# A change to a kernel

A Trainium2 kernel in raw Bass. Each change is traced through the code before it is run; then its result is given, and at the end why.

## The inputs

From the reference program:

~~~python
D_MODEL = 1024
BATCH = 1
SEQ = 256
DEPTH = 4
CHUNK = 64
N_MIXERS = 3
HEAD_DIM = 64
N_HEADS = D_MODEL // HEAD_DIM
D_FF = -(-8 * D_MODEL // (3 * 256)) * 256
RMS_EPS = 1e-6
ROPE_THETA = 10000.0
RW_DECAY_LORA = max(32, int(round(1.8 * D_MODEL ** 0.5 / 32)) * 32)
RW_AAA_LORA = max(32, int(round(1.8 * D_MODEL ** 0.5 / 32)) * 32)
RW_MV_LORA = max(32, int(round(1.3 * D_MODEL ** 0.5 / 32)) * 32)
RW_GATE_LORA = max(32, int(round(0.6 * D_MODEL ** 0.8 / 32)) * 32)
RW_GN_EPS = HEAD_DIM * 1e-5
SB_QBLOCK = 128
DS_TOPK_MAX = 256
DS_IDX_HEADS = 8
DS_IDX_DIM = 64
DS_QBLOCK = CHUNK
DS_IN_WIDTH = 3 * D_MODEL + DS_IDX_HEADS * DS_IDX_DIM + DS_IDX_DIM + DS_IDX_HEADS
N_RWKV = (DEPTH + 2) // 3
N_SB = (DEPTH + 1) // 3
N_DSA = DEPTH // 3
DEPTH_2 = 2
N_HEADS_A = 8
N_HEADS_B = 8
D_A = N_HEADS_A * HEAD_DIM
D_B = N_HEADS_B * HEAD_DIM
D_MIX = D_A + D_B
D_IN = 4 * D_A + 4 * D_B
DILATED_PATTERNS = ((128, 1), (512, 4), (2048, 16))
MOBA_BLOCK = 256
def setup_inputs(seed=0):
    out = dict(first_inputs(seed))
    for name, value in second_inputs(seed + 1).items():
        if name != "x":
            out[name + "_2"] = value
    return out
def setup_inputs(seed=0):
    import zlib
    import numpy as np
    out = dict(_drawn_inputs(seed))
    spreads = {}
    factors = {'norm_mix': 2.905,
     'norm_ffn': 3.805,
     'rw_w1': 8.0,
     'rw_w2': 8.0,
     'rw_a0': 3.064,
     'rw_v0': 8.0,
     'rw_v1': 3.494,
     'rw_v2': 3.455,
     'rw_k_k': 5.496,
     'rw_k_a': 3.096,
     'rw_ln_w': 7.155,
     'rw_ln_b': 6.515,
     'ds_q_norm': 8.0,
     'ds_k_norm': 8.0,
     'pre_norm_gain_2': 3.163,
     'post_norm_gain_2': 19.067,
     'b_ada_2': 3.278}
    for name, (base, spread) in spreads.items():
        noise = np.random.default_rng([zlib.crc32(name.encode()), seed]).standard_normal(out[name].shape)
        drawn = base * np.exp(spread * noise) if base else spread * noise
        out[name] = jnp.asarray(drawn.astype(out[name].dtype))
    for name, factor in factors.items():
        out[name] = (out[name] * factor).astype(out[name].dtype)
    return out
~~~

## The kernel

This version passes the check below. Parts that the changes do not touch are left out, as marked.

~~~python
from contextlib import ExitStack
import numpy as np
import concourse.bass as bass
from concourse import mybir
ALU = mybir.AluOpType
ACT = mybir.ActivationFunctionType
F32 = mybir.dt.float32
F32R = mybir.dt.float32r
I32 = mybir.dt.int32
AX_X = mybir.AxisListType.X
P = 128
D = 1024
S = 256
KD = D // P
FF = 2816
HD = 64
EPS = 1e-6
GN_EPS = HD * 1e-5
NEG = -1e30
GONE = -3e38
RAW = 3
# ... lines 22 to 24 left out
LEVELS = (2, 4, 8, 16, 32)
def const_table():
# ... lines 27 to 50 left out
    R = np.zeros((P, P))
    R[src, i] = sign
    add("rot1", R)
    r = HD // 4 // 2
    R = np.zeros((P, P))
# ... lines 56 to 76 left out
    k2 = np.arange(S)[None, :]
# ... lines 78 to 84 left out
    off, at = {}, 0
# ... lines 86 to 88 left out
    return np.ascontiguousarray(np.concatenate([a for _, a in parts], 1)), off, kept
class Book:
# ... lines 91 to 94 left out
    def up(self, name, *keys):
        self.n[name] += 1
        for k in keys:
            self.value[name, k] = self.n[name]
        return self.sems[name], 1
    def now(self, name):
        return self.sems[name], self.n[name]
    def mark(self, name, key):
        self.value[name, key] = self.n[name]
    def at(self, name, key):
        return self.sems[name], 1 if self.rehearsal else self.value[name, key]
# ... lines 106 to 108 left out
def build(nc, A, out_ap, OFF, NCONST):
    ctx = ExitStack()
    with ctx:
        def sb(name, shape, dt=F32):
            return ctx.enter_context(nc.sbuf_tensor(name, shape, dt))
        def sem(name):
            return ctx.enter_context(nc.semaphore(name))
        X = sb("X", [P, KD, S])
# ... lines 117 to 121 left out
        BUF = {}
# ... lines 123 to 130 left out
        lor = sb("lor", [P, S])
        wc = sb("wc", [P, KD, 4])
# ... lines 133 to 138 stand in the diff
        PS2 = [ctx.enter_context(nc.psum_tensor(f"ps{i}", [P, 2, 512], F32)) for i in range(4)]
        PSB = [PS2[i // 2][:, i % 2, :] for i in range(8)]
        book = Book({n: sem(f"s_{n}") for n in ("unit", "mm", "hi", "act", "lo", "dve", "pool")})
        up, at, mark = book.up, book.at, book.mark
        s_raw = [sem(f"s_raw{i}") for i in range(RAW)]
# ... lines 144 to 146 left out
        s_down, s_tail, s_lora_up, s_v2 = (sem(f"s_{n}") for n in ("down", "tail", "lora_up", "v2"))
        def C(name, a=0, b=None):
            o, n = OFF[name]
            return CT[:, o + a:o + (n if b is None else b)]
        def bc8(name):
            return C(name).unsqueeze(1).to_broadcast([P, 8, HD])
        def FM(i):
            return BUF[i][:, :].rearrange("p (k t) -> p k t", k=KD)
        def TM(i):
            return BUF[i][:, :].rearrange("p (j c) -> p j c", j=2)
        def two(ap):
            return ap.rearrange("p (k t) -> p k t", k=2)
        def q8(ap):
            return ap.rearrange("p (q t) -> p q t", q=8)
        def GR(i):
            return BUF[i][:, :].rearrange("p (j r q t) -> p j r q t", j=2, r=2, q=8)
# ... lines 163 to 165 left out
        def side(m, g):
            return CROSSED[m][2 * g[0] + g[1]]
        def stays(m, g):
            return side(m, g) == side(2 * m, g)
        def pairs_at(m):
            if m in (4, 16):
                return ((0, 0), (0, 1)), ((1, 0), (1, 1))
            return ((0, 0), (1, 0)), ((0, 1), (1, 1))
        def now_by(m, g):
            return "dve" if m == 1 or stays(m, g) else "act"
        def product_by(m, g):
# ... lines 177 to 179 left out
        def pair(t, g):
# ... lines 181 to 195 left out
        plan, first_piece = [], {}
        def plan_w(w, c0, count, kt=KD):
            v = wview(w)
            for g in range(count):
                for k0 in range(0, kt, 8):
                    kn = min(8, kt - k0)
# ... lines 202 to 249 left out
        for j_, (split, kn, pieces) in enumerate(plan):
# ... lines 251 to 258 left out
        def PS(*key):
            return PSB[bank_of[key]]
        def bank(e, key, *free):
            i = cur["bank"] % 8
            cur["bank"] += 1
            for ev in bank_free.get(i, ()):
                e.wait_ge(*at(*ev))
            bank_free[i], bank_of[key] = free, i
            return PSB[i]
# ... lines 268 to 294 left out
        def halves(u):
            kn = units[u][2]
# ... lines 297 to 300 left out
                e.wait_ge(book.sems["lo"], u + 1)
# ... lines 302 to 317 left out
                e.wait_ge(book.sems["lo"], u + 1)
# ... lines 319 to 332 left out
                e.wait_ge(book.sems["lo"], u + 1)
# ... lines 334 to 351 left out
        def hi(e, count=2):
            for u in range(cur["hi"], min(cur["hi"] + count, len(units))):
                j, k0, kn = units[u]
                e.wait_ge(s_raw[j % RAW], landed[j])
                if u >= UNITS:
                    e.wait_ge(book.sems["unit"], u - UNITS + 1)
                e.activation(wh[:, u % UNITS, 0:kn * 256], raw[:, j % RAW, k0 * 256:(k0 + kn) * 256], ACT.Copy).then_inc(*up("hi"))
                cur["hi"] = u + 1
        def lo(e, count=2):
            for u in range(cur["lo"], min(cur["lo"] + count, len(units))):
                j, k0, kn = units[u]
                e.wait_ge(book.sems["hi"], u + 1)
                e.wait_ge(s_raw[j % RAW], landed[j])
                if u >= UNITS:
                    e.wait_ge(book.sems["unit"], u - UNITS + 1)
                e.tensor_tensor(wl[:, u % UNITS, 0:kn * 256], raw[:, j % RAW, k0 * 256:(k0 + kn) * 256],
                                wh[:, u % UNITS, 0:kn * 256].bitcast(F32), ALU.subtract).then_inc(*up("lo"))
                cur["lo"] = u + 1
# ... lines 370 to 377 left out
        def v2(name):
# ... lines 379 to 388 left out
        for nm in ("ds_q_norm", "ds_k_norm"):
# ... lines 390 to 392 left out
            for hh in range(2):
                row_loads[2].append((rows[2][r:r + 1, hh * 64:hh * 64 + 64], A[nm]))
        nc_all = 256 + n_rows[2]
        pos_i = BUF[12][:, 1536:1536 + S].bitcast(I32)
        xin = TM(0)
# ... lines 398 to 404 stand in the diff
        cos2, sin2 = rope_keep[:, 0, :], rope_keep[:, 1, :]
        rb = rstd[:, :].unsqueeze(1).to_broadcast([P, 2, S])
        SQ = FM(8)
        edec = float(np.exp(-0.5))
# ... lines 409 to 411 left out
        def ada_load(e, i):
            w = wview(A["w_ada_2"][i // 12])[:, :, (i % 12) * 256:(i % 12) * 256 + 256]
# ... lines 414 to 420 stand in the diff
        def load_tail(e, n):
            e.dma_start(tail[:, :, 0:32], wview(A["rw_g1"][n])[:, :, 128:160]).then_inc(s_tail, 16)
            if n:
                e.dma_start(tail[:, :, 32:64], wview(A["rw_v1"][0])).then_inc(s_tail, 16)
# ... lines 425 to 430 left out
        def sync_program(e):
# ... lines 432 to 435 left out
            tables = {first_piece["sb"] + 3: ("sb", BUF[12][:, 0:768], "sbm", 768),
                      first_piece["ds"] + 3: ("ds", BUF[9][:, 0:512], "cos1", 512),
                      first_piece["hy", 0] + 3: (("hy", 0), BUF[9][:, 0:768], "dil", 768),
                      first_piece["hy", 1] + 3: (("hy", 1), BUF[9][:, 0:768], "dil", 768)}
            for j in range(len(plan)):
                if j == 1:
                    load_up(e, 0)
# ... lines 443 to 448 stand in the diff
                    for engine in ("mm", "unit", "act", "dve", "pool"):
                        e.wait_ge(*at(engine, ("ffn", 0)))
                    e.dma_start(pos_i, A["positions_2"].to_broadcast([P, S])).then_inc(s_pos, 16)
                if j == first_piece["ffn", 2] + RAW + 3:
# ... lines 453 to 455 left out
                    load_tail(e, 1)
# ... lines 457 to 465 stand in the diff
                        e.wait_ge(*at(engine, ("tables", stage)))
                    o = OFF[name][0]
                    e.dma_start(dst, A["const"][:, o:o + width]).then_inc(s_tab, 16)
# ... lines 469 to 485 left out
                        e.wait_ge(book.sems["lo"], last_unit[j - RAW] + 1)
# ... lines 487 to 572 left out
        def pe_to_tm(e, key, src, j):
            for g in range(2):
                o = bank(e, (*key, g), ("act", (*key, g)))
                for u in range(4):
# ... lines 577 to 583 stand in the diff
                src = parts_of(*((HH, HL), (XH, XL))[p])
                fm_block(e, ("full", n, m, g), KD, src, [[("dve", ("xml", n, m, k // 2))] for k in range(KD)] if g == 0 else None,
                         ("dve", ("vmix", n, g)) if n and m == 2 else ("act", ("full", n, m, g)))
# ... lines 587 to 590 left out
            for g in range(4):
                o = bank(e, ("w2", n, g), ("act", ("w2", n, g)))
                q = bank(e, ("a2", n, g), ("act", ("a2", n, g)))
                for m in range(2):
                    c = slice(g * 256 + m * P, g * 256 + m * P + P)
                    i = e.matmul(o[:, m * S:(m + 1) * S], lora_up[0:64, c], lor[0:64, :], start=True, stop=True, skip_group_check=True)
                    if m:
# ... lines 598 to 636 stand in the diff
                        for par in range(2):
                            i = e.matmul(os[par][half(b), p_ * HD:p_ * HD + HD], L[half(par), p_, tk], Rr[half(par), p_, tk],
                                         start=True, stop=True, skip_group_check=True)
                            if p_ == 7 and b == 1:
                                i.then_inc(*up("mm", (kind, n, j, par)))
# ... lines 642 to 653 left out
            groups = [(j, par) for j in range(2) for par in range(2)]
            def quarters(key, m, pair, side_in, side_out, L, Rr, by):
                os = [bank(e, (key, n, m, *g), (by(m, g), (key, n, m, *g))) for g in pair]
                for p_ in range(8):
                    for b in range(2):
                        for o, g in zip(os, pair):
                            a = b ^ side_in(g) ^ side_out(g)
                            i = e.matmul(o[half(b), p_ * HD:p_ * HD + HD], L[half(a), g[0], g[1], p_, :], Rr[half(a), g[0], g[1], p_, :],
                                         start=True, stop=True, skip_group_check=True)
                            if p_ == 7 and b == 1:
# ... lines 664 to 679 stand in the diff
                        e.wait_ge(*(at("pool", ("Tt", n, *g)) if m == 2 else at(now_by(m // 2, g), ("tt", n, m // 2, *g))))
                    if m != LEVELS[-1]:
                        quarters("t", m, pair, s_in, straight, Tt, X1, now_by)
                    quarters("tt", m, pair, s_in, s_out, X1, Tt, now_by)
            for j in range(2):
                gram("pb", j, Pm, Bt_)
# ... lines 686 to 719 stand in the diff
                os = [bank(e, ("tp", n, j, a), ("act", ("tp", n, j, a))) for a in range(2)]
                e.wait_ge(*at("act", ("pTM", n, j, 1)))
                for par in range(2):
                    e.wait_ge(*at(now_by(32, (j, par)), ("tt", n, 32, j, par)))
                for p_ in range(8):
                    for par in range(2):
                        hd = (2 * p_ + par) * HD
                        for a in range(2):
                            i = e.matmul(os[a][half(par), p_ * HD:p_ * HD + HD], pTM[half(a), j, hd:hd + HD], Tt[half(a), j, par, p_, :],
# ... lines 729 to 734 stand in the diff
                for m in range(2):
                    c = (2 * g + m) * P
                    e.matmul(o[:, m * S:(m + 1) * S], g2[:, c:c + P], sg[:, 0, :], start=True, stop=False, skip_group_check=True)
                    i = e.matmul(o[:, m * S:(m + 1) * S], g2[0:32, D + c:D + c + P], sg[0:32, 1, :], start=False, stop=True, skip_group_check=True)
# ... lines 739 to 745 left out
                    product(o, j, par, Tt, tile_of(Lk, j, par), True).then_inc(*up("mm", ("u", n, 2 * j, par)))
# ... lines 747 to 823 left out
            from_state(3)
# ... lines 825 to 831 stand in the diff
                e.matmul(o[:, :], C("cent"), Y[:, 2 * g:2 * g + 2, :], start=True, stop=True, skip_group_check=True).then_inc(*up("mm", ("cen", n, g)))
            for g in range(4):
                o = bank(e, ("var", n, g), ("act", ("var", n, g)))
                e.wait_ge(*at("act", ("ysq", n, g)))
                e.matmul(o[:, :], C("bavg"), sq[:, 2 * g:2 * g + 2, :], start=True, stop=True, skip_group_check=True).then_inc(*up("mm", ("var", n, g)))
            pe_out_proj(e, layer, parts_of(XH, XL), [[("dve", ("yl", n, k // 2))] for k in range(KD)])
        def pe_stickbreak(e, layer):
# ... lines 839 to 842 left out
            q_, k_, V = FM(1), FM(4), TM(5)
# ... lines 844 to 857 left out
            G = 4
# ... lines 859 to 1128 left out
        def log_and_exp(e):
            e.preload_act_table_set("natural_log_exp_and_others")
# ... lines 1131 to 1212 left out
        def act_rwkv(e, layer, n):
# ... lines 1214 to 1220 stand in the diff
                        e.wait_ge(*at(*ev))
                    e.wait_ge(*at("dve", ("xm", n, m, g)))
                    e.activation(pair(hi_, g), mix_slot(g), ACT.Copy).then_inc(*up("act", ("xmh", n, m, g)))
            def evac(m, g, dst):
                e.wait_ge(*at("unit", ("full", n, m, g)))
                i = e.activation(dst[:, 2 * g:2 * g + 2, :], two(PS("full", n, m, g)[:, :]), ACT.Copy)
                if m == 1:
                    e.wait_ge(*at("mm", ("g", n)))
                    for u in range(2):
                        i = e.activation(kk[:, 2 * g + u, :], PS("full", n, m, g)[:, u * S:u * S + S], ACT.Copy, scale=col("rw_k_k", 2 * g + u, n))
                i.then_inc(*up("act", ("full", n, m, g)))
            def sigmoids(key, g, bias, dst, a):
                e.wait_ge(*at("mm", (key, n, g)))
                o = PS(key, n, g)
                e.activation(dst[:, 2 * g, :], o[:, 0:S], ACT.Sigmoid, bias=col(bias, 2 * g, a))
                e.activation(dst[:, 2 * g + 1, :], o[:, S:2 * S], ACT.Sigmoid, bias=col(bias, 2 * g + 1, a)).then_inc(*up("act", (key, n, g)))
# ... lines 1237 to 1246 left out
            e.activation(lor[64:128, :], PS("wa", n)[64:128, 0:S], ACT.Copy).then_inc(*up("act", ("wa", n)))
            prepare(0, XH)
            e.wait_ge(*at("mm", ("g", n)))
            e.activation(sg[:, 0, :], PS("g", n)[:, 0:S], ACT.Sigmoid).then_inc(*up("act", ("g", n)))
# ... lines 1251 to 1256 stand in the diff
            W, Wi = FM(10), cum
            e.wait_ge(*at("dve", ("cum", n)))
# ... lines 1259 to 1300 stand in the diff
                e.wait_ge(*at("mm", key))
                e.activation(dst, PS(*key)[:, :], ACT.Copy, scale=scale).then_inc(*up("act", key))
# ... lines 1303 to 1348 stand in the diff
                    e.wait_ge(*at("mm", ("tt", n, 32, 1, 1)))
                e.wait_ge(*at("mm", ("u", n, c, 0)))
                e.activation(Un[half(a), j, 0, :], PS("u", n, j, 0)[half(a), :], ACT.Copy, scale=-1.0).then_inc(*up("act", ("un", n, c, 0)))
# ... lines 1352 to 1371 left out
            sq, rn = FM(0), FM(1)
# ... lines 1373 to 1384 left out
        def act_stickbreak(e, layer):
            barrier(e, "act", ("sb", 0))
            mark("act", ("tables", "sb"))
            O = FM(6)
# ... lines 1389 to 1445 left out
        def act_dsa(e, layer):
            barrier(e, "act", ("ds", 0))
            hf, q_, k_, V, O = FM(0), FM(1), FM(4), TM(5), FM(6)
# ... lines 1449 to 1609 left out
        def scalar_program(e):
# ... lines 1611 to 1623 left out
            for g in range(2):
                for j in range(2):
                    e.wait_ge(*at("mm", ("end", g, j)))
                    e.activation(xo[:, j, g * 512:g * 512 + 512], PS("end", g, j)[:, :], ACT.Copy).then_inc(*up("act", ("end", g, j), "x out"))
        MX, NM, SM, RS = ([small[:, o + 8 * i:o + 2 + 8 * i] for i in range(4)] + [small[:, z:z + 2]]
# ... lines 1629 to 1635 stand in the diff
                e.wait_ge(*at("mm", ("cols", t)))
# ... lines 1637 to 1701 left out
        def dve_add_x(e, tag, layer, gain):
            key = "o" if tag == "o" else "d"
            for g in range(4):
# ... lines 1705 to 1709 left out
                xs = X[:, 2 * g:2 * g + 2, :]
# ... lines 1711 to 1756 left out
        def dve_mod(e, t):
            e.wait_ge(*at("mm", ("mod", t)))
            l_, a_ = t // 6, 4 * (t % 6)
            c_b = COL["b_ada_2"] + 4 * t
# ... lines 1761 to 1768 stand in the diff
                e.scalar_tensor_tensor(out=h[:, k, :], in0=src, scalar=col("norm_mix", k, layer), in1=rstd[:, :],
                                       op0=ALU.mult, op1=ALU.mult).then_inc(*up("dve", ("h", n, k)))
            for g in range(4):
                c = slice(2 * g, 2 * g + 2)
# ... lines 1773 to 1792 left out
            def new_key(g):
# ... lines 1794 to 1800 left out
                e.wait_ge(*now("dve"))
                e.wait_ge(*at("act", ("full", n, 1, g)))
                e.tensor_tensor(k_[:, c, :], k_[:, c, :], mix_slot(g), ALU.mult).then_inc(*up("dve", ("k2", n, g)))
            W, Wi = FM(10), cum
# ... lines 1805 to 1830 stand in the diff
                e.wait_ge(*at("unit", ("full", n, 2, g)))
                e.wait_ge(*at("act", ("v2", n, g)))
                e.tensor_tensor(vf[:, c, :], vf[:, c, :], v, ALU.subtract).then_inc(*up("dve"))
# ... lines 1834 to 1840 stand in the diff
                dve_lora(e, 0, 5)
            prepare(0, (XH, XL), ("dve", ("xml", n, 1, 3)))
# ... lines 1843 to 1854 left out
# ... lines 1855 to 1883 stand in the diff
                    i = e.tensor_tensor(q8(BM[:, j, par, :]), q8(PS("bp", n, j, par)[:, :]), bc8("lv2"), ALU.mult)
                    i.then_inc(*up("dve", ("bm", n, 2, j, par), *([("bp read", n, j, par)] if j else [])))
                for par in range(2):
                    if j:
# ... lines 1888 to 1894 stand in the diff
                            if m > 2:
# ... lines 1896 to 1901 stand in the diff
                            for name, dst in (("t", T), ("tt", Tt)):
                                if name == "t" and m == LEVELS[-1]:
                                    continue
# ... lines 1905 to 1924 stand in the diff
                e.tensor_scalar(Un[half(a), j, 1, :], PS("u", n, j, 1)[half(a), :], -1.0, None, ALU.mult).then_inc(*up("dve", ("un", n, c, 1)))
# ... lines 1926 to 1957 left out
            rn, gw = FM(1), FM(7)
# ... lines 1959 to 1976 left out
        def dve_stickbreak(e, layer):
            barrier(e, "dve", ("sb", 0))
            mark("dve", ("tables", "sb"))
            q_, k_, V, O = FM(1), FM(4), TM(5), FM(6)
            sbb = BUF[12][:, 384:768]
            for i in range(8):
# ... lines 1983 to 1985 left out
                dst, scale = (q_, 0.125) if i < 4 else (k_, 1.0)
                g = i % 4
                e.wait_ge(*at("unit", ("sb", "qk", i)))
                e.scalar_tensor_tensor(out=dst[:, 2 * g:2 * g + 2, :], in0=two(PS("sb", "qk", i)[:, :]), scalar=scale, in1=rb,
                                       op0=ALU.mult, op1=ALU.mult).then_inc(*up("dve", ("sb", "qk", i)))
            rt = small[:, 96:98]
            e.wait_ge(*at("mm", ("sb", "rt")))
            e.tensor_copy(rt.unsqueeze(2), PS("sb", "rt")[:, 0:2 * P].rearrange("p (j c) -> p j c", j=2)[:, :, 0:1]).then_inc(*up("dve", ("sb", "rt")))
# ... lines 1994 to 2003 left out
            G = 4
# ... lines 2005 to 2011 left out
                    e.tensor_copy(sp_[g % 2][:, c], PS("sb", "z", hh)[:, 0:384]).then_inc(*up("dve"))
# ... lines 2013 to 2025 left out
                    e.tensor_tensor(at_[g % 2][:, u * 384:u * 384 + 384], PS("sb", "w", hh)[:, 0:384], sbb, ALU.add).then_inc(*up("dve", ("sb", "w", hh)))
# ... lines 2027 to 2029 left out
                    e.tensor_copy(O[:, p_, :], PS("sb", "o", p_)[:, 0:256]).then_inc(*up("dve", ("sb", "o", p_)))
# ... lines 2031 to 2175 left out
        def dve_hybrid(e, layer):
# ... lines 2177 to 2293 left out
            for g in range(4):
# ... lines 2295 to 2297 left out
                xs = X[:, 2 * g:2 * g + 2, :]
# ... lines 2299 to 2313 left out
        def pool_square(e, tag):
            for g in (1, 2):
                e.wait_ge(*at("act", ("sq", tag, g)))
                e.wait_ge(*at("act", ("sq", tag, 0)) if g == 1 else at("pool", ("sq", tag, 1)))
                e.tensor_tensor(SQ[:, 0:2, :], SQ[:, 0:2, :], SQ[:, 2 * g:2 * g + 2, :], ALU.add).then_inc(*up("pool", ("sq", tag, g)))
        def pool_ffn(e, layer):
# ... lines 2320 to 2329 stand in the diff
                        x = q8(dst[:, j, par, :])
                        e.wait_ge(*at("dve", (kind, n, j, par)))
# ... lines 2332 to 2358 left out
        def pool_lo_parts(e):
            hf = FM(0)
# ... lines 2361 to 2456 left out
~~~

## The check

Each version is built for the chip and then run in the instruction-level simulator with its race detector on. The run must end, and the outputs must be finite and agree with the reference within bounds. A version can fail by a data race, a semaphore race, a deadlock, NaN or inf, wrong values, a read of memory that it has not written, or a refusal by the build. The simulator fills memory that was never written with NaN and refuses most reads of bytes that still belong to an earlier tile.

## Change 1, to the kernel above

~~~diff
--- before.py
+++ after.py
@@ -133,6 +133,7 @@
         state = sb("state", [P, KD, HD])
         small = sb("small", [P, 128])
         small_rows = sb("small_rows", [P, 128])
+        v2_rows = sb("v2_rows", [P, D])
         mod = sb("mod", [P, 2, 24])
         scb = sb("scb", [P, KD, 32])
         rope_keep = sb("rope_keep", [P, 2, S])
@@ -398,7 +399,7 @@
         def col(name, k, a=0):
             c = COL[name] + a * KD + k
             return cols[:, c:c + 1]
-        bias_eps, bias_gn, bias10 = small[:, 120:121], small[:, 121:122], small[:, 122:123]
+        bias_eps, bias_gn, bias10, bias_max, bias_least = (small[:, i:i + 1] for i in range(120, 125))
         sc_, ka1, gp = small[:, 16:24], small[:, 0:16], small[:, 24:32]
         def stats(s_):
             return small[:, 32 + 16 * s_:48 + 16 * s_]
@@ -414,7 +415,7 @@
             e.dma_start(whole(KD, 256)(ada_slot[i % 3]), w).then_inc(s_ada[i % 3], 16)
         down, down_mixed = (BUF[i][:, :].rearrange("p (k n) -> p k n", k=KD) for i in (9, 10))
         tail, tail_mixed = (BUF[12][:, o:o + 512].rearrange("p (k n) -> p k n", k=KD) for o in (1024, 1536))
-        lora_up, v2_up = BUF[6][:, 1024:2048], BUF[6][32:64, 0:1024]
+        lora_up, v2_up = BUF[6][:, 1024:2048], v2_rows[32:64, :]
         def load_down(e, n):
             for name, a, z in (("rw_w1", 0, 64), ("rw_a1", 64, 128), ("rw_g1", 128, 256)):
                 e.dma_start(down[:, :, a:z], wview(A[name][n])[:, :, 0:z - a]).then_inc(s_down, 16)
@@ -443,6 +444,7 @@
                     load_tail(e, 0)
                     e.dma_start(CT[:, FIRST:NCONST], A["const"][:, FIRST:NCONST]).then_inc(s_rest, 16)
                 if j == RAW:
+                    e.dma_start(v2_up, A["rw_v2"][0]).then_inc(s_v2, 16)
                     for dst, src in row_loads[2]:
                         e.dma_start(dst, src).then_inc(s_rows[2], 16)
                 if j == first_piece["ffn", 0] + RAW + 3:
@@ -457,9 +459,6 @@
                 if j == first_piece["down", 2] + RAW + 3:
                     e.wait_ge(*at("dve", ("hl", 2, 10)))
                     load_up(e, 1)
-                if j == first_piece["rw", 1] + RAW + 1:
-                    e.wait_ge(*at("dve", ("d", 2, 2)))
-                    e.dma_start(v2_up, A["rw_v2"][0]).then_inc(s_v2, 16)
                 if j in tables:
                     stage, dst, name, width = tables[j]
                     for engine in ("mm", "unit", "act", "dve", "pool"):
@@ -577,7 +576,7 @@
                     i = e.transpose(o[:, u * 128:u * 128 + 128], src[:, 4 * g + u, j * 128:j * 128 + 128], ident)
                 i.then_inc(*up("mm", (*key, g)))
         def pe_rwkv(e, layer, n):
-            h, sq = FM(0), FM(0)
+            h, sq = FM(0), FM(6)
             if n:
                 pe_rms(e, ("rms w", n), None, ("f", layer - 1))
             def full(m, p, g):
@@ -598,39 +597,30 @@
                         i.then_inc(*up("mm", ("w2", n, g)))
                     i = e.matmul(q[:, m * S:(m + 1) * S], lora_up[64:128, c], lor[64:128, :], start=True, stop=True, skip_group_check=True)
                 i.then_inc(*up("mm", ("a2", n, g)))
+            def key_norm(g):
+                o = bank(e, ("kn", n, g), ("act", ("kn", n, g)))
+                e.wait_ge(*at("act", ("kksq", n, g)))
+                e.matmul(o[:, :], C("bones"), sq[:, 2 * g:2 * g + 2, :], start=True, stop=True, skip_group_check=True).then_inc(*up("mm", ("kn", n, g)))
             for g in range(4):
                 full(1, 0, g)
             if n == 0:
                 pe_late_rows(e)
+            for g in range(3):
+                key_norm(g)
             full(0, 1, 0)
+            key_norm(3)
+            full(0, 1, 1)
             pe_lora(e, ("gv", n), tail, tail_mixed, 0, 64 if n else 32, h, ("dve", ("lora tail", n)))
-            for g in range(4):
-                o = bank(e, ("kn", n, g), ("dve", ("kn", n, g)))
-                e.wait_ge(*at("act", ("kksq", n, g)))
-                e.matmul(o[:, :], C("bones"), sq[:, 2 * g:2 * g + 2, :], start=True, stop=True, skip_group_check=True).then_inc(*up("mm", ("kn", n, g)))
-            for g in range(1, 4):
-                full(0, 1, g)
-            if n:
-                e.wait_ge(*at("act", ("gv", n)))
-                e.wait_ge(s_v2, 16)
-                for g in range(4):
-                    o = bank(e, ("v2", n, g), ("act", ("v2", n, g)))
-                    for m in range(2):
-                        c = slice(g * 256 + m * P, g * 256 + m * P + P)
-                        i = e.matmul(o[:, m * S:(m + 1) * S], v2_up[:, c], lor[32:64, :], start=True, stop=True, skip_group_check=True)
-                    i.then_inc(*up("mm", ("v2", n, g)))
-            for g in range(4):
-                full(2, 0, g)
-            R_, Kp, v_, Bt_, Pm, term = FM(4), FM(5), FM(13 if n == 0 else 6), FM(8), FM(0), FM(12)
-            V, pTM, bTM, kTM = TM(9), TM(7), TM(0), TM(8)
-            T, Tt, X1, BM, Lk, KR, Un = GR(11), GR(14), GR(2), GR(10), GR(3), GR(1), GR(2)
-            BR = GR(6 if n == 0 else 13)
+            full(0, 1, 2)
+            R_, Kp, v_, Bt_, Pm, term = FM(4), FM(5), FM(13), FM(8), FM(9), FM(9)
+            V, pTM, bTM, kTM = TM(2), TM(3), TM(1), TM(8)
+            T, Tt, X1, BM, Lk, KR, BR, Un = GR(6), GR(12), GR(7), GR(0), GR(11), GR(10), GR(14), GR(0)
             TP = BUF[5][:, :].rearrange("p (c q t) -> p c q t", c=4, q=8)
             def gram(kind, j, L, Rr, crossed=0):
                 os = [bank(e, (kind, n, j, par), *gram_free(kind, j, par)) for par in range(2)]
                 for p_ in range(8):
                     if p_ % 4 == 0:
-                        e.wait_ge(*at("dve", ("PB" if kind in ("bp", "pb", "bq") else "RK", n, p_ // 4)))
+                        e.wait_ge(*at("dve", ({"kp": "K", "br": "R", "kr": "R"}.get(kind, "PB"), n, p_ // 4)))
                     for b in range(2):
                         a = b ^ crossed
                         tk = slice(j * P + 64 * a, j * P + 64 * a + 64)
@@ -664,16 +654,17 @@
                                 i.then_inc(*up("mm", (key, n, m, *g)))
             def straight(g):
                 return 0
-            def level(m):
+            def first_products(m):
+                for pair in pairs_at(m):
+                    for g in pair:
+                        e.wait_ge(*at("pool" if m > 2 else "dve", ("bm", n, m, *g)))
+                        e.wait_ge(*(at("pool", ("T", n, *g)) if m == 2 else at(now_by(m // 2, g), ("t", n, m // 2, *g))))
+                    quarters("xs", m, pair, straight, lambda g: side(m, g), BM, T, product_by)
+            def second_products(m):
                 def s_in(g):
                     return side(m, g)
                 def s_out(g):
                     return side(2 * m, g)
-                for pair in pairs_at(m):
-                    for g in pair:
-                        e.wait_ge(*at("pool" if m > 2 else "dve", ("bm", n, m, *g)))
-                        e.wait_ge(*(at("pool", ("T", n, *g)) if m == 2 else at(now_by(m // 2, g), ("t", n, m // 2, *g))))
-                    quarters("xs", m, pair, straight, s_in, BM, T, product_by)
                 for pair in pairs_at(m):
                     for g in pair:
                         e.wait_ge(*at(product_by(m, g), ("xs", n, m, *g)))
@@ -686,34 +677,43 @@
             for j in range(2):
                 gram("bp", j, Bt_, Pm)
             gram("bq", 1, Bt_, Pm, 1)
-            for g in range(4):
-                o = bank(e, ("term", n, g), ("act", ("term", n, g)))
-                e.wait_ge(*at("dve", ("RK", n, g // 2)))
-                e.matmul(o[:, :], C("bones"), term[:, 2 * g:2 * g + 2, :], start=True, stop=True, skip_group_check=True).then_inc(*up("mm", ("term", n, g)))
-            level(2)
+            full(0, 1, 3)
+            first_products(2)
+            if n:
+                e.wait_ge(*at("act", ("gv", n)))
+                e.wait_ge(s_v2, 16)
+                for g in range(4):
+                    o = bank(e, ("v2", n, g), ("act", ("v2", n, g)))
+                    for m in range(2):
+                        c = slice(g * 256 + m * P, g * 256 + m * P + P)
+                        i = e.matmul(o[:, m * S:(m + 1) * S], v2_up[:, c], lor[32:64, :], start=True, stop=True, skip_group_check=True)
+                    i.then_inc(*up("mm", ("v2", n, g)))
+            for g in range(4):
+                full(2, 0, g)
+                second_products(LEVELS[g])
+                if g < 3:
+                    first_products(LEVELS[g + 1])
+            for j in range(2):
+                gram("kp", j, Kp, Pm)
+            for j in range(2):
+                pe_to_tm(e, ("pTM", n, j), Pm, j)
             e.wait_ge(*at("dve" if n else "act", ("vmix", n, 3) if n else ("full", n, 2, 3)))
             for j in range(2):
                 pe_to_tm(e, ("V", n, j), v_, j)
-            for j in range(2):
-                gram("kp", j, Kp, Pm)
-            level(4)
+            first_products(32)
             for j in range(2):
                 gram("br", j, Bt_, R_)
+            second_products(32)
             for j, par in groups:
                 e.wait_ge(*at("act", ("V", n, j, 1)))
                 e.wait_ge(*at("dve", ("kp", n, j, par)))
                 o = bank(e, ("G", n, j, par), ("act", ("G", n, j, par)))
                 hd = lambda p_: (2 * p_ + par) * HD
                 product(o, j, par, Lk, lambda a, p_: V[half(a), j, hd(p_):hd(p_) + HD]).then_inc(*up("mm", ("G", n, j, par)))
-            level(8)
             for j in range(2):
-                pe_to_tm(e, ("pTM", n, j), Pm, j)
-            level(16)
+                pe_to_tm(e, ("bTM", n, j), Bt_, j)
             for j in range(2):
                 gram("kr", j, Kp, R_)
-            for j in range(2):
-                pe_to_tm(e, ("bTM", n, j), Bt_, j)
-            level(32)
             for j in range(2):
                 pe_to_tm(e, ("kTM", n, j), Kp, j)
             for j in range(2):
@@ -729,6 +729,10 @@
                                          start=True, stop=True, skip_group_check=True)
                             if p_ == 7 and par == 1:
                                 i.then_inc(*up("mm", ("tp", n, j, a)))
+            for g in range(4):
+                o = bank(e, ("term", n, g), ("act", ("term", n, g)))
+                e.wait_ge(*at("dve", ("term", n, g // 2)))
+                e.matmul(o[:, :], C("bones"), term[:, 2 * g:2 * g + 2, :], start=True, stop=True, skip_group_check=True).then_inc(*up("mm", ("term", n, g)))
             jg, g2 = raw_piece(e)
             def gate(g):
                 o = bank(e, ("gate", n, g), ("dve", ("term gated", n, g)), ("act", ("gate", n, g)))
@@ -825,7 +829,7 @@
             gate(2)
             new_y(3)
             gate(3)
-            Y, sq = FM(10), FM(0)
+            Y, sq = FM(6), FM(0)
             for g in range(4):
                 o = bank(e, ("cen", n, g), ("dve", ("cen", n, g)))
                 e.wait_ge(*at("act", ("y", n, 3)))
@@ -1214,7 +1218,7 @@
             h, d = FM(0), FM(1)
             if n:
                 act_rstd(e, ("rms w", n))
-            R_, k_, v_, cum, a_, vmix, kk = FM(4), FM(5), FM(13 if n == 0 else 6), FM(7), FM(8), FM(1), FM(9)
+            R_, k_, v_, cum, a_, vmix, kk, sq = FM(4), FM(5), FM(13), FM(7), FM(8), FM(14), FM(9), FM(6)
             def prepare(m, hi_, *free):
                 for g in range(4):
                     for ev in free:
@@ -1251,6 +1255,17 @@
             for g in range(4):
                 sigmoids("w2", g, "rw_w0", cum, n)
                 sigmoids("a2", g, "rw_a0", a_, n)
+            def key_squares(g):
+                e.wait_ge(*at("act", ("full", n, 1, g)))
+                e.activation(sq[:, 2 * g:2 * g + 2, :], kk[:, 2 * g:2 * g + 2, :], ACT.Square).then_inc(*up("act", ("kksq", n, g)))
+            def key_norm(g):
+                x = sq[:, 2 * g:2 * g + 2, :]
+                e.wait_ge(*at("mm", ("kn", n, g)))
+                e.activation(x, two(PS("kn", n, g)[:, :]), ACT.Relu, scale=2.0 ** 20, bias=bias_max).then_inc(*up("act", ("kn", n, g)))
+                e.wait_ge(*at("act", ("kn", n, g)))
+                e.activation(x, x, ACT.Ln, bias=bias_least).then_inc(*up("act", ("rn1", n, g)))
+                e.wait_ge(*at("act", ("rn1", n, g)))
+                e.activation(x, x, ACT.Exp, scale=-0.5, bias=bias10).then_inc(*up("act", ("rn", n, g)))
             hi(e)
             evac(1, 0, k_)
             log_and_exp(e)
@@ -1259,42 +1274,29 @@
             e.activation(W, cum, ACT.Exp, scale=-edec).then_inc(*up("act", ("W", n)))
             e.wait_ge(*at("act", ("W", n)))
             e.activation(Wi, cum, ACT.Exp, scale=edec).then_inc(*up("act", ("Wi", n)))
+            key_squares(0)
             for g in range(1, 4):
                 hi(e)
                 evac(1, g, k_)
+                key_squares(g)
+            for g in range(3):
+                key_norm(g)
             prepare(2, HH, ("unit", ("full", n, 1, 3)))
             hi(e)
             evac(0, 0, R_)
+            key_norm(3)
+            hi(e)
+            evac(0, 1, R_)
             e.wait_ge(*at("mm", ("gv", n)))
             e.activation(sg[0:32, 1, :], PS("gv", n)[0:32, 0:S], ACT.Sigmoid).then_inc(*up("act", ("gv", n)))
             if n:
                 e.wait_ge(*at("mm", ("a2", n, 3)))
                 e.activation(lor[32:64, :], PS("gv", n)[32:64, 0:S], ACT.Copy).then_inc(*up("act", ("gv", n)))
-            sq, rn = FM(0), FM(0)
-            for g in range(4):
-                e.wait_ge(*at("dve", ("xm", n, 2, 3)))
-                e.activation(sq[:, 2 * g:2 * g + 2, :], kk[:, 2 * g:2 * g + 2, :], ACT.Square).then_inc(*up("act", ("kksq", n, g)))
-            hi(e)
-            e.wait_ge(*at("dve", ("kn", n, 3)))
-            e.activation(rn, rn, ACT.Ln, scale=2.0 ** 20).then_inc(*up("act", ("rn1", n)))
-            e.wait_ge(*at("act", ("rn1", n)))
-            e.activation(rn, rn, ACT.Exp, scale=-0.5, bias=bias10).then_inc(*up("act", ("rn", n)))
-            evac(0, 1, R_)
             hi(e)
             evac(0, 2, R_)
-            hi(e)
-            evac(0, 3, R_)
-            if n:
-                for g in range(4):
-                    sigmoids("v2", g, "rw_v0", vmix, 0)
-            for g in range(4):
-                hi(e)
-                if n == 0:
-                    evac(2, g, v_)
-            log_and_exp(e)
-            term, V = FM(12), TM(9)
-            Y, pTM, bTM, kTM = FM(10), TM(7), TM(0), TM(8)
-            X1, Lk, Un, T, Tt, Bt = (BUF[b][:, :].rearrange("p (j r x) -> p j r x", j=2, r=2) for b in (2, 3, 2, 11, 14, 1))
+            term, V = FM(9), TM(2)
+            Y, pTM, bTM, kTM = FM(6), TM(3), TM(1), TM(8)
+            X1, Lk, Un, T, Tt, Bt = (BUF[b][:, :].rearrange("p (j r x) -> p j r x", j=2, r=2) for b in (7, 11, 0, 6, 12, 1))
             TP = BUF[5][:, :].rearrange("p (c x) -> p c x", c=4)
             groups = [(j, par) for j in range(2) for par in range(2)]
             def copy_out(key, dst, scale=1.0):
@@ -1303,46 +1305,60 @@
             def to_tm(key, dst):
                 for g in range(2):
                     copy_out((*key, g), dst[:, g * 512:g * 512 + 512])
-            def level(m):
+            def first_products(m):
                 for pair in pairs_at(m):
                     for g in pair:
                         if stays(m, g):
                             if m > 2:
                                 e.wait_ge(*at("mm", ("tt", n, m // 2, *g)))
                             copy_out(("xs", n, m, *g), X1[:, g[0], g[1], :])
+            def second_products(m):
                 for pair in pairs_at(m):
                     for g in pair:
                         if not stays(m, g):
                             if m != LEVELS[-1]:
                                 copy_out(("t", n, m, *g), T[:, g[0], g[1], :])
                             copy_out(("tt", n, m, *g), Tt[:, g[0], g[1], :])
-            e.wait_ge(*at("dve", ("vmix", n, 3) if n else ("xml", n, 2, 3)))
             for j, par in groups:
                 e.wait_ge(*at("mm", ("bp", n, j, par)))
                 e.wait_ge(*at("dve", ("bp read", n, j, par)))
                 e.activation(Bt[:, j, par, :], PS("bp", n, j, par)[:, :], ACT.Copy).then_inc(*up("act", ("Bt", n, j, par)))
-            for g in range(4):
-                e.wait_ge(*at("mm", ("term", n, g)))
-                e.activation(term[:, 2 * g:2 * g + 2, :], two(PS("term", n, g)[:, :]), ACT.Copy).then_inc(*up("act", ("term", n, g)))
-            level(2)
+            hi(e)
+            evac(0, 3, R_)
+            e.wait_ge(*at("dve", ("K", n, 1)))
+            first_products(2)
+            if n:
+                for g in range(4):
+                    sigmoids("v2", g, "rw_v0", vmix, 0)
+            for g in range(4):
+                hi(e, 1)
+                if n == 0:
+                    evac(2, g, v_)
+                second_products(LEVELS[g])
+                hi(e, 1)
+                if g < 3:
+                    first_products(LEVELS[g + 1])
+            log_and_exp(e)
+            for j in range(2):
+                to_tm(("pTM", n, j), pTM[:, j, :])
             for j in range(2):
                 to_tm(("V", n, j), V[:, j, :])
-            level(4)
+            first_products(32)
+            second_products(32)
             for j, par in groups:
                 copy_out(("G", n, j, par), Lk[:, j, par, :])
-            level(8)
-            for j in range(2):
-                to_tm(("pTM", n, j), pTM[:, j, :])
-            level(16)
             for j in range(2):
                 to_tm(("bTM", n, j), bTM[:, j, :])
-            level(32)
             for j in range(2):
                 to_tm(("kTM", n, j), kTM[:, j, :])
+            e.wait_ge(*at("dve", ("term", n, 1)))
             for j in range(2):
                 for a in range(2):
                     e.wait_ge(*at("mm", ("kTM", n, 1, 1)))
                     copy_out(("tp", n, j, a), TP[:, 2 * j + a, :])
+            for g in range(4):
+                e.wait_ge(*at("mm", ("term", n, g)))
+                e.activation(term[:, 2 * g:2 * g + 2, :], two(PS("term", n, g)[:, :]), ACT.Copy).then_inc(*up("act", ("term", n, g)))
             def negate_u(c):
                 j, a = c // 2, c % 2
                 if c == 0:
@@ -1629,7 +1645,8 @@
                           for o, z in ((32, 88), (34, 90), (36, 92), (38, 94)))
         now = book.now
         def dve_setup(e):
-            for o_, v_ in ((bias_eps, EPS), (bias_gn, GN_EPS), (bias10, 10.0 * float(np.log(2.0)))):
+            least = 2.0 ** 20 * 1e-24
+            for o_, v_ in ((bias_eps, EPS), (bias_gn, GN_EPS), (bias10, 10.0 * float(np.log(2.0))), (bias_max, -least), (bias_least, least)):
                 i = e.memset(o_, v_)
             i.then_inc(*up("dve", "constants"))
             for t in range(2):
@@ -1761,8 +1778,8 @@
             e.tensor_tensor(mod[:, l_, a_:a_ + 4], PS("mod", t)[:, 0:4], cols[:, c_b:c_b + 4], ALU.add).then_inc(*up("dve", ("mod", t)))
         def dve_rwkv(e, layer, n):
             h, d = FM(0), FM(1)
-            R_, k_, v_, cum, a_, vmix, kk = FM(4), FM(5), FM(13 if n == 0 else 6), FM(7), FM(8), FM(1), FM(9)
-            rn, term, Pm, vf = FM(0), FM(12), FM(0), FM(13)
+            R_, k_, cum, a_, vmix, kk = FM(4), FM(5), FM(7), FM(8), FM(14), FM(9)
+            rn, term, Pm, vf = FM(6), FM(9), FM(9), FM(13)
             e.wait_ge(*at("act", (("rms w", n), "rstd")))
             for k in range(KD):
                 src = X[:, k, :] if n else PS("x", k // 2)[:, (k % 2) * S:(k % 2) * S + S]
@@ -1805,26 +1822,29 @@
             k4, w4, p4 = (t.rearrange("p k (c u) -> p k c u", u=HD) for t in (kk, W, Pm))
             def erase_and_write(hf):
                 c = slice(4 * hf, 4 * hf + 4)
-                e.wait_ge(*at("act", ("rn", n)))
+                e.wait_ge(*at("act", ("rn", n, 2 * hf + 1)))
                 e.wait_ge(*at("act", ("Wi", n)))
-                e.tensor_tensor(kk[:, c, :], kk[:, c, :], rn[:, c, :], ALU.mult).then_inc(*up("dve", ("kkn", n, hf)))
-                e.wait_ge(*at("dve", ("kkn", n, hf)))
-                e.tensor_tensor(p4[:, c, :, 1:HD], k4[:, c, :, 1:HD], w4[:, c, :, 0:HD - 1], ALU.mult)
-                e.tensor_copy(p4[:, c, :, 0:1], k4[:, c, :, 0:1])
+                e.tensor_tensor(kk[:, c, :], kk[:, c, :], rn[:, c, :], ALU.mult).then_inc(*up("dve"))
+                e.wait_ge(*now("dve"))
                 e.tensor_tensor(a_[:, c, :], kk[:, c, :], a_[:, c, :], ALU.mult).then_inc(*up("dve"))
                 e.wait_ge(*now("dve"))
+                e.tensor_tensor(p4[:, c, :, 1:HD], k4[:, c, :, 1:HD], w4[:, c, :, 0:HD - 1], ALU.mult)
                 e.tensor_tensor(a_[:, c, :], a_[:, c, :], Wi[:, c, :], ALU.mult).then_inc(*up("dve", ("PB", n, hf)))
-            def read_and_key(hf):
+            def key_decay(hf):
+                c = slice(4 * hf, 4 * hf + 4)
+                e.wait_ge(*at("dve", ("k2", n, 2 * hf + 1)))
+                e.tensor_tensor(k_[:, c, :], k_[:, c, :], Wi[:, c, :], ALU.mult).then_inc(*up("dve", ("K", n, hf)))
+            def read_decay(hf):
                 c = slice(4 * hf, 4 * hf + 4)
                 e.wait_ge(*at("act", ("full", n, 0, 2 * hf + 1)))
+                e.tensor_copy(wc[:, c, :], w4[:, c, :, HD - 1]).then_inc(*up("dve"))
+                e.tensor_tensor(R_[:, c, :], R_[:, c, :], W[:, c, :], ALU.mult).then_inc(*up("dve", ("R", n, hf)))
+            def own_term(hf):
+                e.wait_ge(*at("mm", ("pTM", n, 1, 1)))
+                e.wait_ge(*at("mm", ("kp", n, 1, 1)))
                 for k in range(4 * hf, 4 * hf + 4):
-                    e.wait_ge(*at("dve", ("k2", n, k // 2)))
                     i = e.scalar_tensor_tensor(out=term[:, k, :], in0=R_[:, k, :], scalar=col("rw_r_k", k, n), in1=k_[:, k, :], op0=ALU.mult, op1=ALU.mult)
                 i.then_inc(*up("dve", ("term", n, hf)))
-                e.tensor_copy(wc[:, c, :], w4[:, c, :, HD - 1]).then_inc(*up("dve"))
-                e.wait_ge(*at("dve", ("term", n, hf)))
-                e.tensor_tensor(R_[:, c, :], R_[:, c, :], W[:, c, :], ALU.mult).then_inc(*up("dve"))
-                e.tensor_tensor(k_[:, c, :], k_[:, c, :], Wi[:, c, :], ALU.mult).then_inc(*up("dve", ("RK", n, hf)))
             def value_mix(g):
                 c = slice(2 * g, 2 * g + 2)
                 v = two(PS("full", n, 2, g)[:, :])
@@ -1834,7 +1854,7 @@
                 e.wait_ge(*now("dve"))
                 e.tensor_tensor(vf[:, c, :], vf[:, c, :], vmix[:, c, :], ALU.mult).then_inc(*up("dve"))
                 e.wait_ge(*now("dve"))
-                e.tensor_tensor(v_[:, c, :], vf[:, c, :], v, ALU.add).then_inc(*up("dve", ("vmix", n, g)))
+                e.tensor_tensor(vf[:, c, :], vf[:, c, :], v, ALU.add).then_inc(*up("dve", ("vmix", n, g)))
             prepare(1, (HH, HL))
             if n == 0:
                 lo(e, 4)
@@ -1855,29 +1875,18 @@
             new_key(3)
             prepare(2, (HH, HL), ("unit", ("full", n, 1, 3)), ("dve", ("k2", n, 3)))
             lo(e)
-            for g in range(4):
-                e.wait_ge(*at("mm", ("kn", n, g)))
-                e.tensor_scalar(rn[:, 2 * g:2 * g + 2, :], two(PS("kn", n, g)[:, :]), 1e-24, None, ALU.max).then_inc(*up("dve", ("kn", n, g)))
-            lo(e)
             erase_and_write(0)
             lo(e)
             erase_and_write(1)
-            lo(e)
-            read_and_key(0)
-            read_and_key(1)
-            for g in range(4):
-                lo(e)
-                if n:
-                    value_mix(g)
-            T, Tt, X1, BM, BR, KR, Lk = (BUF[b][:, :].rearrange("p (j r x) -> p j r x", j=2, r=2) for b in (11, 14, 2, 10, 6 if n == 0 else 13, 1, 3))
-            Un = BUF[2][:, :].rearrange("p (j r x) -> p j r x", j=2, r=2)
-            Y = FM(10)
+            T, Tt, X1, BM, BR, KR, Lk, Un = (BUF[b][:, :].rearrange("p (j r x) -> p j r x", j=2, r=2) for b in (6, 12, 7, 0, 14, 10, 11, 0))
+            Y = FM(6)
             def masked(kind, j, par, dst, name):
                 e.wait_ge(*at("mm", (kind, n, j, par)))
                 e.tensor_tensor(q8(dst[:, j, par, :]), q8(PS(kind, n, j, par)[:, :]), bc8(name), ALU.mult).then_inc(*up("dve", (kind, n, j, par)))
             groups = [(j, par) for j in range(2) for par in range(2)]
             for j, par in groups:
                 masked("pb", j, par, T, "nm1T")
+            lo(e)
             for j in range(2):
                 for par in range(2):
                     e.wait_ge(*at("mm", ("bp", n, j, par)))
@@ -1888,7 +1897,9 @@
                         masked("bq", j, par, Tt, "nm1")
                     else:
                         e.tensor_tensor(q8(Tt[:, j, par, :]), q8(PS("bp", n, j, par)[:, :]), bc8("nm1"), ALU.mult).then_inc(*up("dve", ("bp read", n, j, par), ("bq", n, j, par)))
-            def level(m):
+            key_decay(0)
+            key_decay(1)
+            def first_products(m):
                 for pair in pairs_at(m):
                     for g in pair:
                         if not stays(m, g):
@@ -1896,6 +1907,7 @@
                                 e.wait_ge(*at("mm", ("tt", n, m // 2, *g)))
                             e.wait_ge(*at("mm", ("xs", n, m, *g)))
                             e.tensor_tensor(q8(X1[:, g[0], g[1], :]), bc8("eye"), q8(PS("xs", n, m, *g)[:, :]), ALU.subtract).then_inc(*up("dve", ("xs", n, m, *g)))
+            def second_products(m):
                 for pair in pairs_at(m):
                     for g in pair:
                         if stays(m, g):
@@ -1905,20 +1917,30 @@
                                 e.wait_ge(*at("mm", (name, n, m, *g)))
                                 x = dst[:, g[0], g[1], :]
                                 e.tensor_tensor(x, x, PS(name, n, m, *g)[:, :], ALU.subtract).then_inc(*up("dve", (name, n, m, *g)))
-            level(2)
+            e.wait_ge(*at("dve", ("K", n, 1)))
+            first_products(2)
+            lo(e)
+            for g in range(4):
+                lo(e, 1)
+                second_products(LEVELS[g])
+                lo(e, 1)
+                if n:
+                    value_mix(g)
+                if g == 0:
+                    read_decay(0)
+                    read_decay(1)
+                if g < 3:
+                    first_products(LEVELS[g + 1])
             for j, par in groups:
                 masked("kp", j, par, Lk, "mU")
-            level(4)
-            for j in range(2):
-                for par in range(2):
-                    masked("br", j, par, BR, "mUi")
-            level(8)
-            level(16)
-            for j in range(2):
-                for par in range(2):
-                    e.wait_ge(*at("pool", ("bm", n, 32, j, par)))
-                    masked("kr", j, par, KR, "mUi")
-            level(32)
+            first_products(32)
+            for j, par in groups:
+                masked("br", j, par, BR, "mUi")
+            second_products(32)
+            own_term(0)
+            own_term(1)
+            for j, par in groups:
+                masked("kr", j, par, KR, "mUi")
             def negate_u(c):
                 j, a = c // 2, c % 2
                 e.wait_ge(*at("mm", ("u", n, c, 1)))
@@ -2320,10 +2342,8 @@
             barrier(e, "pool", ("ffn", layer))
             pool_square(e, ("f", layer))
         def pool_rwkv(e, layer, n):
-            term = FM(12)
-            v_ = FM(13 if n == 0 else 6)
-            T, Tt, Bt, BM = (BUF[b][:, :].rearrange("p (j r x) -> p j r x", j=2, r=2) for b in (11, 14, 1, 10))
-            e.wait_ge(*at("dve", ("RK", n, 1)))
+            term, v_ = FM(9), FM(13)
+            T, Tt, Bt, BM = (BUF[b][:, :].rearrange("p (j r x) -> p j r x", j=2, r=2) for b in (6, 12, 1, 0))
             for dst, kind, key in ((T, "pb", "T"), (Tt, "bq", "Tt")):
                 for par in range(2):
                     for j in range(2):
~~~

### Trace

**Step 1. The hunks, in order.**
- Allocation: `v2_rows` [P, D] fp32, 4 KiB per partition.
- `col` area: `bias_max`, `bias_least` become `small` columns 123 and 124.
- `v2_up` moves from BUF[6] to `v2_rows[32:64]`. Its DMA moves to `j == RAW`, and the later load with its wait on `("d", 2, 2)` goes.
- PE: `sq` becomes FM(6). `key_norm` is spread between `full` blocks, its bank now freed by ACT. V, pTM, bTM, T, Tt, X1, BM, Lk, KR, BR and Un change buffers. Gram waits split into PB, K and R. `level` splits into `first_products` and `second_products`, interleaved with `full(2, 0, g)`. `term` moves to the end and Y to FM(6).
- ACT: squares and the norm chain go per g, the level order changes, and vmix sits in FM(14).
- DVE: two memsets, `Pm` in place of kk, `key_decay`, `read_decay`, `own_term`, vmix result into `vf`, new loop.
- Pool: new buffers, and the RK wait goes.

**Step 2. Is the norm arithmetic right?** ACT computes Relu(2^20 x − least), Ln(that + least), then Exp(−0.5·L + 10 ln 2). That equals max(x, 1e-24)^−0.5. Each step waits on `("kn")` or `("rn1")`, so the same-engine reads are ordered. The bias columns are written before `"constants"`.

**Step 3. FM(6) against `lora_up` = BUF[6][:, 1024:2048].** ACT writes squares g = 2, 3 into those columns. By then `sigmoids("a2", 3)` has waited on the last PE read of `lora_up`. The overwrite by Relu waits on `mm ("kn", n, g)`. DVE reads rn before it writes T in the same buffer. Ordered.

**Step 4. `Pm` on top of kk.** kk is scaled, then a wait, then a_ = kk·a_, then a wait, then p4[1:] = k4[1:]·w4[:-1]. Input and output are the same elements, and column 0 of each chunk keeps kk, which replaces the removed copy. No value is lost.

**Step 5. `own_term` on decayed operands.** R·W times k·Wi gives R·k, because W and Wi are exp(∓edec·cum) at the same time step. Term overwrites Pm after the waits on `mm ("pTM", n, 1, 1)` and `("kp", n, 1, 1)`. R's own write is ordered through the `masked("br")` wait, since PE waited on `("R", n, 1)` first. ACT waits on `("term", n, 1)` before it writes TP over BUF[5].

**Step 6. Other reused bytes.** X1 in BUF[7] covers Wi: ACT and DVE both wait on `("K", n, 1)`. bTM in BUF[1] covers Pool's Bt: PE passed `("bm", n, 32)` before the bTM transposes. vmix in 14 is written after `mm ("v2", ...)`, which follows `full(0, 1, 3)`. Where HH, HL, XH and XL lie is left out. V in 2 and pTM in 3 come after `full(2, 0, 3)`, so an overlap there would be ordered too.

**Step 7. hi and lo counts.** ACT's printed `hi` calls supply 24 units from `evac(1, 0)` on, before and after (the loop has 1 + 1 per g). DVE's `lo` calls after `prepare(2)` supply 16 in both. Whether two `lo` calls suffice ahead of `masked("pb")` depends on lines left out, so nothing is concluded from them.

**Step 8. Banks in the new interleaving: can PE wait for something behind itself?** `bank` hands out `cur["bank"] % 8` strictly in turn and waits for the previous holder's `free` event. For n = 1, `full(2, 0, g)` has the free event `("dve", ("vmix", 1, g))`.

Hand run for n = 1, g = 0, with the full's bank called b:
- `full(2, 0, 0)`: bank b (one key, one [128, 512] PS region, as `PS("full", n, m, g)` shows).
- `second_products(2)`, first pair ((0,0),(1,0)): `quarters("t")` takes b+1, b+2, and `quarters("tt")` takes b+3, b+4.
- Second pair ((0,1),(1,1)): `quarters("t")` takes b+5, b+6. `quarters("tt")` takes b+7 and b+8, which is b again.

`os = [bank(...) for g in pair]` stands before every matmul of that call. So PE waits for `("vmix", 1, 0)` before it issues any `tt` product of the second pair.

**Step 9. Who gives `("vmix", 1, 0)`?** DVE, in the order `lo(e, 1)`, `second_products(LEVELS[g])`, `lo(e, 1)`, `if n: value_mix(g)`. Inside `second_products(2)`, for each group with `stays(m, g)`, DVE does `e.wait_ge(*at("mm", (name, n, m, *g)))` for "t" and then "tt". If (0,1) or (1,1) stays at m = 2, DVE waits for a `tt` that PE has not issued, and PE waits for a vmix that DVE has not reached. The instruction streams are in order, so neither can step past.

**Step 10. Does a second-pair group stay?** The `CROSSED` table is left out. The printed lines constrain it: `gram("bq", 1, ..., 1)` crosses only j = 1, so the m = 2 sides split by j. `pairs_at` puts one j of each kind in a pair at 2 and 8, and the two par of one j at 4 and 16. That choice fits pairs with one staying (DVE) and one changing (ACT) group. For example, m = 4 sides by par would make (1,1) stay.

The same count recurs at g = 1, 2 and 3 with levels 4, 8 and 16. Each has one full and eight product banks, because "t" is skipped only at 32. Escape would need every second-pair group at all four levels to change sides, leaving DVE nothing there.

**Step 11. n = 0, and the old order.** For n = 0 the free event is `("act", ("full", 0, 2, g))`, and ACT runs `evac(2, g, v_)` before its `second_products`, so bank b is freed in time. The first block therefore runs. In the old order DVE did all four `value_mix` calls before any level, so the cycle is new. With DEPTH = 4, N_RWKV is 2 and n = 1 does execute.

**Step 12. Remaining places.** The `v2_up` load now writes private bytes once, and PE waits `s_v2, 16`. In `value_mix`, in-place writes to `vf` have waits between them. Pool still waits on `("pb")` and `("bq")` per group.

**Step 13. Weighing.** The data placement and arithmetic hold in the printed lines. The bank cycle in the second recurrent layer does not: PE's ninth bank after `full(2, 0, 0)` needs `value_mix(0)`, which sits behind DVE's wait on that product. It does not depend on timing, only on a staying group in a second pair, which the pairing makes very likely. The forecast is a deadlock at n = 1. The remaining doubt is the unprinted `CROSSED` table and `fm_block`.

Verdict before the run: it deadlocks (chance of passing: 13 in 100).

### Result

The version deadlocked.

~~~text
DeadlockException: Deadlock detected!
simulate(): machine quiescent with 43 timeline(s) still parked — deadlock:
  core 0 I-10553: parked on SemWait { wait: SyncWait { sync_type: semaphore, id: 105, ant_name: Some("s_dve"), wait_mode: sem_ge_imm, wait_value: Some(777), wait_reg: None }, receive_overhead_ns: 29 }
  core 0 I-18843: parked on SemWait { wait: SyncWait { sync_type: semaphore, id: 101, ant_name: Some("s_mm"), wait_mode: sem_ge_imm, wait_value: Some(354), wait_reg: None }, receive_overhead_ns: 8 }
  core 0 I-23094: parked on SemWait { wait: SyncWait { sync_type: semaphore, id: 101, ant_name: Some("s_mm"), wait_mode: sem_ge_imm, wait_value: Some(355), wait_reg: None }, receive_overhead_ns: 7 }
[cut]
~~~

## Trying a fix

Steps 8 and 9 found it. I-10553's wait for `s_dve` 777 is likely PE's for `("vmix", 1, 0)`; `s_mm` 354 and 355 on I-18843 and I-23094 are likely the unissued second-pair `tt` products. The list is cut. `value_mix(g)` must precede DVE's `second_products`.

~~~diff
--- before.py
+++ after.py
@@ -1923,8 +1923,8 @@
             for g in range(4):
                 lo(e, 1)
+                if n:
+                    value_mix(g)
                 second_products(LEVELS[g])
                 lo(e, 1)
-                if n:
-                    value_mix(g)
                 if g == 0:
                     read_decay(0)
~~~

PE issues `full(2, 0, g)` before `second_products(LEVELS[g])`, and ACT gives all four `("v2", 1, g)` before its loop, so `value_mix(g)` needs nothing behind PE's ninth bank. DVE's product waits already needed that full block with only the first `lo(e, 1)` done, so the weight supply is no tighter. The in-place writes keep their waits. The remaining risk is a race or wrong values in the rest of n = 1, which the deadlock hid. Chance of passing: 83 in 100.

The patched version passed the check.

The run confirms that the mix can precede the level's products. The patched version was not run on a chip. The patch cures the fault and keeps the interleaving on PE; DVE's products of a level now follow that level's mix. "`value_mix(g)` must precede" is too strong: a mix between DVE's two pairs would also free the bank in time. What the forecast says of DVE's product waits leans on the unprinted `CROSSED`.

## Why change 1 failed

The rule comes from the code: an engine that frees a PSUM bank has to reach that step without waiting for anything that PE issues behind the bank's reuse. `bank` waits before any product of its `quarters` call. Before the change, DVE did all four mixes before any level, so the banks of `full(2, 0, g)` were freed first.

A chip would be harmed too (not run): these are real semaphore waits in program order, and the Trainium skill's page on debugging hangs lists unsatisfiable semaphore waits as a hang cause.

The trace in hindsight. Steps 8 and 9 decided it: the bank count, then DVE's order.

Step 13 miscounts: "PE's ninth bank after `full(2, 0, 0)`". The bank is the eighth after that block's own, b+8, and the ninth only when the full's bank is included, as step 8 has it.

Step 10 rested on the unprinted `CROSSED` table and guessed that a second-pair group stays. The patch moves only the mix, past DVE's second `lo(e, 1)` as well as its product waits, so its passing does not by itself show that DVE waits for such a group. Two parked `s_mm` waits with adjacent values fit one staying and one changing group at the first level, but the messages do not name the keys. Step 7 left the `lo` supply open. The patched version keeps the same `lo` calls in the same order, and it passes. It also leaves the overlaps of steps 3 to 6 as they were.

To carry over. When blocks that share a rotating set of PSUM banks are interleaved, count the banks from each holder to its reuse. Then check that the engine freeing the holder reaches that step before it waits, directly or through another engine, for anything issued behind the reuse.
